# A change to a kernel

A Trainium2 kernel in raw Bass. Each change is traced through the code before it is run; then its result is given, and at the end why.

## The inputs

From the reference program:

~~~python
D_MODEL = 1024
BATCH = 1
SEQ = 512
DEPTH = 2
D_MIX = D_MODEL
D_FF = 4 * D_MODEL
NORM_EPS = 1e-5
SHORT_CONV = 4
ATT_HEAD_DIM = 64
ATT_Q_HEADS = (D_MIX // 2) // ATT_HEAD_DIM
ATT_KV_HEADS = ATT_Q_HEADS // 4
ATT_WINDOW = 128
ROPE_THETA = 500000.0
ROPE_DIM = ATT_HEAD_DIM // 4
ML_HEADS = 4
ML_V_DIM = (D_MIX // 2) // ML_HEADS
ML_QK_DIM = ML_V_DIM // 2
ML_CHUNK = 128
ML_NORM_EPS = 1e-6
SSM_HEAD_DIM = 64
SSM_HEADS = (D_MIX // 2) // SSM_HEAD_DIM
SSM_GROUPS = 2
SSM_STATE = 128
SSM_CHUNK = 128
RW_HEAD_DIM = 64
RW_HEADS = (D_MIX // 2) // RW_HEAD_DIM
RW_DECAY_LORA = 64
RW_AAA_LORA = 64
RW_GATE_LORA = 128
RW_LN_EPS = 64e-5
N_EVEN = (DEPTH + 1) // 2
N_ODD = DEPTH // 2
ATT_Q_W = ATT_Q_HEADS * ATT_HEAD_DIM
ATT_KV_W = ATT_KV_HEADS * ATT_HEAD_DIM
ML_QK_W = ML_HEADS * ML_QK_DIM
ML_V_W = ML_HEADS * ML_V_DIM
EVEN_IN = ATT_Q_W + 2 * ATT_KV_W + 2 * ML_QK_W + 2 * ML_V_W + 2 * ML_HEADS
EVEN_OUT = ATT_Q_W + ML_V_W
SSM_INNER = SSM_HEADS * SSM_HEAD_DIM
~~~

The reference program's inputs, by name, type and shape:

~~~text
x: float32 [1, 512, 1024]
mix_norm: float32 [2, 1024]
mlp_norm: float32 [2, 1024]
w_up: float32 [2, 1024, 4096]
w_down: float32 [2, 4096, 1024]
e_w_in: float32 [1, 1024, 2312]
e_w_out: float32 [1, 1024, 1024]
att_sinks: float32 [1, 8]
ml_conv_w: float32 [1, 4, 512]
ml_conv_b: float32 [1, 512]
ml_i_bias: float32 [1, 4]
ml_f_bias: float32 [1, 4]
ml_norm: float32 [1, 512]
o_w_in: float32 [1, 1024, 3336]
o_w_out: float32 [1, 1024, 1024]
ssm_conv_w: float32 [1, 4, 1024]
ssm_conv_b: float32 [1, 1024]
ssm_dt_bias: float32 [1, 8]
ssm_a_log: float32 [1, 8]
ssm_d: float32 [1, 8]
ssm_norm: float32 [1, 512]
rw_mu: float32 [1, 1792]
rw_w0: float32 [1, 512]
rw_w2: float32 [1, 64, 512]
rw_a0: float32 [1, 512]
rw_a2: float32 [1, 64, 512]
rw_g2: float32 [1, 128, 512]
rw_k_k: float32 [1, 512]
rw_k_a: float32 [1, 512]
rw_r_k: float32 [1, 8, 64]
rw_ln_w: float32 [1, 512]
rw_ln_b: float32 [1, 512]
final_norm: float32 [1024]
~~~

## The kernel

This version passes the check below. Parts that the changes do not touch are left out, as marked.

~~~python
from contextlib import ExitStack
import numpy as np
import concourse.bass as bass
from concourse import mybir
F32 = mybir.dt.float32
F32R = mybir.dt.float32r
ALU = mybir.AluOpType
ACT = mybir.ActivationFunctionType
AX = mybir.AxisListType
P = 128
T = 512
NT = T // P
D = 1024
KT = D // P
FF = 4096
SW = P
# ... lines 17 to 183 left out
    def low_merge(n):
        yield "d", n
        yield "t_low", n
    def products(n, *which):
        for i in which:
            yield "mats", n, i
    yield from products(0, 0)
    for n in range(NT):
        yield "rv_tok", n
    yield "p_low", 0
    yield from products(0, 1)
    for n in range(NT):
        yield "z_tok", n
    yield from low_merge(0)
    yield from products(0, 2, 3)
    yield from halves("p_high", 0)
    yield "rk_tok", 0
    yield "rb_tok", 0
    yield from halves("t_high", 0)
    for t in range(NT):
        yield "g_tok", t
    for n in range(NT):
        more = n + 1 < NT
        yield "rhs", n
        if more:
            yield from products(n + 1, 0)
        else:
            for f in range(4):
                yield "y_ssm", f
        yield "u", n
        if more:
            yield "p_low", n + 1
            yield from products(n + 1, 1)
        yield "y", n
        if more:
            yield from low_merge(n + 1)
            yield "s_rw", n
            yield "y_tok", n
            yield "rk_tok", n + 1
            yield "rb_tok", n + 1
            yield from halves("p_high", n + 1)
            yield from products(n + 1, 2, 3)
            yield from halves("t_high", n + 1)
        else:
            yield "y_tok", n
X_LAG = 2
STAGE_AT = 13056
ARENA = STAGE_AT + 2 * P
UP = [("m1", 0), ("m1", 1), ("m2", 0), ("m2", 1), ("m5", 0), ("m6", 0), ("m3", 0), ("m7", 0), ("m4", 0),
      ("m5", 1), ("m6", 1), ("m3", 1), ("m7", 1), ("m4", 1)]
U = {key: u for u, key in enumerate(UP)}
NUP = len(UP)
HT = T // 2
PLACES = ["A0", "A1", "B0", "B1", "C0", "C1", "E0", "E1"]
READS = {"m1": "A", "m2": "B", "m5": "A", "m6": "A", "m3": "E", "m7": "C", "m4": "A"}
DOWN_AT = ["B0", "E0", "C0", "A0", "B1", "E1", "C1", "A1"]
X_BANK, Z_BANK, V_BANK, D_BANK = 0, 2, 4, 6
BANK_OF = {"m1": X_BANK, "m6": X_BANK, "m7": X_BANK, "m5": Z_BANK, "m3": Z_BANK, "m2": V_BANK, "m4": V_BANK}
COPIES = [("m1", 0), ("m5", 0), ("m1", 1), ("m6", 0), ("m7", 0), ("m5", 1), ("m6", 1), ("m7", 1)]
QUARTERS = [("c11", 0), ("c11", 1), ("c12", 0), ("c22", 0), ("c21", 0), ("c12", 1), ("c22", 1), ("c21", 1)]
LOWS = [("c11", 0), ("c11", 1), ("c12", 0), ("c22", 0), ("c21", 0), ("c12", 1), ("c22", 1), ("c21", 1)]
POOL_SUMS = [("t1", 0), ("t3", 0), ("t1", 1), ("t3", 1)]
DVE_SUMS = [("t2", 0), ("t4", 0), ("t2", 1), ("t4", 1)]
SUM_OF = {"m5": "t1", "m6": "t2", "m7": "t3", "m4": "t4"}
DOWN_K = [0, 1, 2, 3, 6, 7, 4, 5]
PLAIN_AT = ["A0", "A1", "B0", "B1"]
def ups(i):
    return NUP if i else KT
def unit(layer, i, u):
    return layer * (2 * KT + 3 * (NUP + KT)) + (i and 2 * KT + (i - 1) * (NUP + KT)) + u
LAYER_UNITS = unit(1, 0, 0)
def pass_index(layer, i):
    return 3 * layer + i - 1
def cut_on_pool(i, u):
    return i == 0 or u >= NUP - 2
def place_name(i, u):
    if i == 0:
        return PLAIN_AT[u % 4]
    return READS[UP[u][0]] + str(UP[u][1]) if u < NUP else DOWN_AT[u - NUP]
LOADS = [(0, u, PLAIN_AT[u % 4]) for u in range(2 * KT)]
LOADS += [(1, "up", name) for name in ("A0", "C0", "E0", "A1", "B0", "C1", "E1", "B1")]
for _i in range(1, 4):
    LOADS += [(_i, NUP + j, DOWN_AT[j]) for j in range(KT)]
    if _i < 3:
        LOADS += [(_i + 1, "up", name) for name in DOWN_AT]
LOAD_COUNT = {}
_loads = {name: 0 for name in PLACES}
for _layer in range(2):
    for _i, _what, _name in LOADS:
        _loads[_name] += 1
        LOAD_COUNT[_layer, _i, _what if _what != "up" else _name] = _loads[_name]
CUT_COUNT = []
_counts = [0, 0]
for _layer in range(2):
    for _i in range(4):
        for _u in range(ups(_i) + KT):
            _on = cut_on_pool(_i, _u)
            _counts[_on] += PARTS if _on else 1
            CUT_COUNT.append((_on, _counts[_on]))
class Plan:
    def __init__(self):
        self.turns = [0] * NBANK
        self.at = {}
        self.next = 0
    def put(self, *key, bank=None, times=1):
        if bank is None:
            bank = self.next
            self.next = (self.next + 1) % NBANK
        assert key not in self.at, key
        self.at[key] = (bank, self.turns[bank])
        self.turns[bank] += times
def make_plan():
    plan = Plan()
    put = plan.put
    out_banks = [[0, 7, 5, 6, 1, 2, 3, 4], list(range(8))]
    turned_banks = [[1, 2, 3, 4], [4, 5, 6, 7]]
    def put_out(layer, j):
        put("out", layer, j, bank=out_banks[layer][j])
    def put_turned(layer, turned):
        for f in range(4):
            put(turned, f, bank=turned_banks[layer][f])
    for k in range(KT):
        put("hn", k)
    for layer in range(2):
# ... lines 308 to 391 left out
def trunk(nc, dram, out):
    PLAN = make_plan()
    with ExitStack() as ctx:
        def sb(name, width):
            return ctx.enter_context(nc.sbuf_tensor(name, [P, width], F32))
        def sem(name):
            return ctx.enter_context(nc.semaphore(name))
# ... lines 399 to 409 left out
        raw_all = sb("raw_w", RING * KT * SW)[:, :]
        raw_w = raw_all.rearrange("p (r k c) -> p r k c", r=RING, c=SW)
        raw_half = raw_all.rearrange("p (r k c) -> p r k c", r=RING, c=2 * SW)
        def sbr(stack, name, width):
            return stack.enter_context(nc.sbuf_tensor(name, [P, width], F32R))
        hi_all = sbr(ctx, "w_hi", CUT * KT * SW)[:, :]
        lo_all = sbr(ctx, "w_lo", CUT * KT * SW)[:, :]
        w_hi = hi_all.rearrange("p (r k c) -> p r k c", r=CUT, c=SW)
        w_lo = lo_all.rearrange("p (r k c) -> p r k c", r=CUT, c=SW)
        hi_half = hi_all.rearrange("p (r k c) -> p r k c", r=CUT, c=2 * SW)
        lo_half = lo_all.rearrange("p (r k c) -> p r k c", r=CUT, c=2 * SW)
# ... lines 421 to 424 left out
        with ExitStack() as inner:
            wx_hi = sbr(inner, "wx_hi", 2 * KT * SW)[:, :]
            wx_lo = sbr(inner, "wx_lo", 2 * KT * SW)[:, :]
# ... lines 428 to 434 left out
            hid_hi = sbr(inner, "hid_hi", KT * T)[:, :].rearrange("p (k t) -> p k t", t=T)
            hid_lo = sbr(inner, "hid_lo", KT * T)[:, :].rearrange("p (k t) -> p k t", t=T)
            d_lo = sbr(inner, "d_lo", 3 * 4 * HT)[:, :].rearrange("p (d k t) -> p d k t", d=3, t=HT)
        arena = sb("arena", ARENA)
        rms_t = sb("rms", T)[:, :]
        stage_t = sb("relu", 2 * (T + 4))
        relu_t = cut(stage_t, 0, 2, T)
        stage = cut(stage_t, 0, 2, T + 4)
        lora = sb("lora", 512 * 2)
        mask_r = sbr(ctx, "mask_r", 2 * P)
        h = cut(h_t, 0, KT, T)
        y_mix = cut(y_t, 0, KT, T)
        spare = cut(arena, 11264, 2, T)
        d_parts = cut(arena, 12288, 4, HT)
        def const(name):
            at, w = MAIN_AT[name]
            return main_t[:, at:at + w]
        ident, ones, upper, blocks = const("ident"), const("ones"), const("upper"), const("blocks")
        eps = const("eps")
        def col_a(name, i):
            return cols_t[:, A_AT[name] + i:A_AT[name] + i + 1]
        def col_b(name, i):
            return cols_t[:, A_N + B_AT[name] + i:A_N + B_AT[name] + i + 1]
        def row(name, width):
            return rows_t[:, R_AT[name]:R_AT[name] + width]
        def over(ap, axis, n):
            v = ap.unsqueeze(axis)
            shape = list(v.shape)
            shape[axis] = n
            return v.to_broadcast(shape)
        def h8(ap):
            return ap.rearrange("p (c d) -> p c d", d=64)
        bank_full = [sem(f"bank_full{b}") for b in range(NBANK)]
        bank_free = [sem(f"bank_free{b}") for b in range(NBANK)]
        w_full = [sem(f"w_full{r}") for r in range(RING)]
        w_high = sem("w_high")
        w_cut = sem("w_cut")
        x_in = [sem(f"x_in{n}") for n in range(NT)]
        gain_in = sem("gain_in")
        x_root = sem("x_root")
        x_normed = sem("x_normed")
        ident_in = sem("ident_in")
        main_in = sem("main_in")
        even_in = sem("even_in")
        stack_in = sem("stack_in")
        rows_in = sem("rows_in")
        lora_in = sem("lora_in")
        out_done = sem("out_done")
        dve_step = sem("dve_step")
        act_step = sem("act_step")
        stack_zero = sem("stack_zero")
        squared = sem("squared")
        rms_root = sem("rms_root")
        normed = sem("normed")
        summed = sem("summed")
        high = sem("high")
        hid_square, hid_high, hid_ready = sem("hid_square"), sem("hid_high"), sem("hid_ready")
        u_full = {name: sem(f"u_full_{name}") for name in PLACES}
        u_high = sem("u_high")
        u_cut_pool, u_cut_dve = sem("u_cut_pool"), sem("u_cut_dve")
        u_done = sem("u_done")
# ... lines 496 to 501 stand in the diff
        def free(eng, *key):
            b, turn = PLAN.at[key]
            if turn:
                eng.wait_ge(bank_free[b], turn)
            return ps[:, b, :]
        def full(eng, *key):
            b, turn = PLAN.at[key]
            eng.wait_ge(bank_full[b], turn + 1)
            return ps[:, b, :]
        def drained(eng, *key):
            b, turn = PLAN.at[key]
            eng.wait_ge(bank_free[b], turn + 1)
        def full_sem(*key):
            return bank_full[PLAN.at[key][0]]
        def free_sem(*key):
            return bank_free[PLAN.at[key][0]]
        base = {}
        n_slots = 0
        for layer in range(2):
            base["in", layer] = n_slots
            n_slots += len(EVEN_SLOTS if layer == 0 else ODD_SLOTS)
            base["out", layer] = n_slots
            n_slots += KT
            base["mlp", layer] = n_slots
        slot_use = []
        for layer in range(2):
            slot_use += [PLAN.at[key] for _, key in (EVEN_SLOTS if layer == 0 else ODD_SLOTS)]
            slot_use += [(None, 2 * layer + i) for i in range(2)]
            slot_use += [PLAN.at["out", layer, j] for j in (1, 3, 4, 5, 6, 7)]
        def place(layer, name):
            p = int(name[1])
            if name[0] in "AB":
                r = (base["mlp", layer] + 2 * (name[0] == "B") + p) % RING
                return raw_all[:, r * KT * SW:(r + 1) * KT * SW]
            y = 2 * p + (name[0] == "E")
            return y_t[:, y * KT * SW:(y + 1) * KT * SW]
        def cut_buffers(layer, i, u):
            r = (unit(layer, i, u) - unit(layer, 0, 0)) % 4
            if r < 2:
                hi, lo, at = wx_hi, wx_lo, r
            else:
                hi, lo, at = hi_all, lo_all, (base["mlp", layer] + r) % CUT
            s = slice(at * KT * SW, (at + 1) * KT * SW)
            return hi[:, s], lo[:, s]
        def unit_cut(eng, layer, i, u, part=PARTS):
            on_pool, count = CUT_COUNT[unit(layer, i, u)]
            if on_pool:
                eng.wait_ge(u_cut_pool, count - PARTS + part)
            else:
                eng.wait_ge(u_cut_dve, count)
        def unit_done(eng, layer, i, u):
            eng.wait_ge(u_done, unit(layer, i, u) + 1)
        def turn_of(table, layer, i, key):
            return len(table) * pass_index(layer, i) + table.index(key) + 1
        def hid_turn(layer, i, key):
            if i == 0:
                return 32 * layer + key + 1
            return 32 * layer + 8 * i + LOWS.index(key) + 1
        def loaded(eng, layer, i, u):
            name = place_name(i, u)
            eng.wait_ge(u_full[name], 16 * LOAD_COUNT[layer, i, u if i == 0 or u >= NUP else name])
# ... lines 563 to 572 left out
        w_in = [dram["e_w_in"][0], dram["o_w_in"][0]]
        w_out = [dram["e_w_out"][0], dram["o_w_out"][0]]
# ... lines 575 to 669 left out
        t1 = cut(late, 5120, 512)
# ... lines 671 to 697 left out
        S = {n: sem(n) for n in names}
        block = ctx.enter_context(nc.Block())
        @block.sync
        def _(sp):
            first = MAIN_AT["ones"][0]
            sp.dma_start(main_t[:, 0:first], dram["main_const"][:, 0:first]).then_inc(ident_in, 16)
            def load_x(n):
                sp.dma_start(x_tok_in[:, n, :], dram["x"][0, n * P:(n + 1) * P, :]).then_inc(x_in[n], 16)
            def load_constants():
                sp.dma_start(main_t[:, first:], dram["main_const"][:, first:]).then_inc(main_in, 16)
                sp.dma_start(even_t, dram["even_const"]).then_inc(even_in, 16)
                for name, n in ROWS:
                    sp.dma_start(row(name, n), dram[name][0:1, :].to_broadcast([P, n])).then_inc(rows_in, 16)
                sp.dma_start(wa2[0:64, :], dram["rw_w2"][0]).then_inc(lora_in, 16)
                sp.dma_start(wa2[64:128, :], dram["rw_a2"][0]).then_inc(lora_in, 16)
                sp.dma_start(g2, dram["rw_g2"][0]).then_inc(lora_in, 16)
            load_x(0)
            sp.dma_start(gain_row, dram["mix_norm"][0:1, :].to_broadcast([P, D])).then_inc(gain_in, 16)
# ... lines 716 to 721 left out
                    sp.wait_ge(w_cut, PARTS * (n - RING + 1))
                sp.dma_start(tile[:, n % RING], src).then_inc(w_full[n % RING], 16)
            for layer in range(2):
                for j, (c0, _) in enumerate(EVEN_SLOTS if layer == 0 else ODD_SLOTS):
                    load(base["in", layer] + j, w_in[layer][:, c0:c0 + SW].rearrange("(k p) c -> p k c", p=P))
                    if layer == 0 and j == 0:
                        load_x(2)
                        load_x(3)
                    if layer == 0 and j == 1:
                        load_constants()
                for i in range(4):
                    rows_, pair = i // 2 * 512, i % 2
                    load(base["out", layer] + i, w_out[layer][rows_:rows_ + 512, pair * 2 * SW:(pair + 1) * 2 * SW]
                         .rearrange("(k p) c -> p k c", p=P), raw_half)
                for j in range(4, KT):
                    load(base["out", layer] + j,
                         w_out[layer][:, j * SW:(j + 1) * SW].rearrange("(k p) c -> p k c", p=P))
                up = dram["w_up"][layer].rearrange("(k two p) c -> two p k c", two=2, p=P)
                down = dram["w_down"][layer].rearrange("(k p) c -> p k c", p=P)
                n0 = base["mlp", layer]
                def load_up(name, i):
                    row, col = {"A": (0, 0), "B": (1, 0), "C": (0, 1), "E": (1, 1)}[name[0]]
                    c0 = i * KT * SW + int(name[1]) * 512 + col * 256
                    sp.dma_start(place(layer, name).rearrange("p (k c) -> p k c", c=256), up[row][:, :, c0:c0 + 256]
                                 ).then_inc(u_full[name], 16)
                def load_tile(name, src):
                    sp.dma_start(place(layer, name).rearrange("p (k c) -> p k c", c=SW), src).then_inc(u_full[name], 16)
                def down_tile(i, j):
                    return down[:, i * KT:(i + 1) * KT, j * SW:(j + 1) * SW]
                def sum_made(sem_, table, i, key):
                    sp.wait_ge(sem_, turn_of(table, layer, i, key))
                whole_up = dram["w_up"][layer].rearrange("(k p) c -> p k c", p=P)
                for u in range(2 * KT):
                    if u < RING:
                        sp.wait_ge(w_cut, PARTS * (n0 - RING + u + 1))
                    else:
                        unit_cut(sp, layer, 0, u - RING)
                    load_tile(PLAIN_AT[u % 4], whole_up[:, :, u * SW:(u + 1) * SW] if u < KT else down_tile(0, u - KT))
                unit_cut(sp, layer, 0, 2 * KT - 4)
                load_up("A0", 1)
                if layer == 0:
                    sp.wait_ge(normed, KT + 4)
                else:
                    sp.wait_ge(S["y_rw_ready"], NT)
                load_up("C0", 1)
                load_up("E0", 1)
                unit_cut(sp, layer, 0, 2 * KT - 3)
                load_up("A1", 1)
                unit_cut(sp, layer, 0, 2 * KT - 2)
                load_up("B0", 1)
                load_up("C1", 1)
                sp.wait_ge(part_low, 5 * (layer + 1))
                load_up("E1", 1)
                unit_cut(sp, layer, 0, 2 * KT - 1)
                load_up("B1", 1)
                for i in range(1, 4):
                    for p in range(2):
                        unit_cut(sp, layer, i, U["m2", p])
                        sum_made(dve_sum, DVE_SUMS, i, ("t4", p))
                        load_tile(DOWN_AT[4 * p], down_tile(i, 4 * p))
                        unit_cut(sp, layer, i, U["m3", p])
                        sum_made(dve_sum, DVE_SUMS, i, ("t2", p))
                        sum_made(pool_sum, POOL_SUMS, i, ("t3", p))
                        load_tile(DOWN_AT[4 * p + 1], down_tile(i, 4 * p + 1))
                        unit_cut(sp, layer, i, U["m7", p])
                        load_tile(DOWN_AT[4 * p + 2], down_tile(i, 4 * p + 2))
                        unit_cut(sp, layer, i, U["m4", p])
                        load_tile(DOWN_AT[4 * p + 3], down_tile(i, 4 * p + 3))
                    if i < 3:
                        for j in range(KT):
                            unit_cut(sp, layer, i, NUP + j)
                            load_up(DOWN_AT[j], i + 1)
            for t in range(NT):
                for half, made in enumerate(("x_out", "x_out_right")):
                    sp.wait_ge(S[made], t + 1)
                    sp.dma_start(out[0, t * P:(t + 1) * P, half * 512:(half + 1) * 512],
                                 arena[:, t * D + half * 512:t * D + (half + 1) * 512]).then_inc(out_done, 16)
            sp.wait_ge(out_done, 16 * 2 * NT)
        @block.gpsimd
        def _(pool):
            n_stack = 0
            nc.gpsimd.memset(arena[:, STAGE_AT:STAGE_AT + 2 * P], 0.0).then_inc(stack_zero, 1)
            pool.wait_ge(stack_zero, 1)
            for tile, spec, at in ((arena[:, STAGE_AT:STAGE_AT + P], STACK_A, A_AT),
                                   (arena[:, STAGE_AT + P:STAGE_AT + 2 * P], STACK_B, B_AT)):
                for name, n in spec:
                    a = dram[name]
                    axes = " ".join("abcd"[:len(a.shape)])
                    flat = a.rearrange(axes + " -> (" + axes + ")") if len(a.shape) > 1 else a
                    pool.dma_start(tile[at[name]:at[name] + n, :], flat.rearrange("(n p) -> n p", p=P)
                                   ).then_inc(stack_in, 16)
                    n_stack += 1
            def low_part(n):
                step = KT // PARTS
                for q in range(PARTS):
                    ks = slice(q * step, (q + 1) * step)
                    nc.gpsimd.tensor_tensor(w_lo[:, n % CUT, ks], raw_w[:, n % RING, ks],
                                            w_hi[:, n % CUT, ks].bitcast(F32), ALU.subtract).then_inc(w_cut, 1)
            for layer in range(2):
                for n in range(base["in", layer], base["mlp", layer]):
                    pool.wait_ge(w_high, n + 1)
                    low_part(n)
                    if n == base["out", 0] + CUT - 1:
                        for t in range(1, NT):
                            pool.wait_ge(S["wi_made"], t)
                            nc.gpsimd.tensor_tensor(q_w[:, t - 1], q_w[:, t - 1], conv_out[:, 0:2, t * P:(t + 1) * P],
                                                    ALU.mult).then_inc(S["q_weighted"], 1)
                        pool.wait_ge(S["o_sig"], 1)
                        for t in range(NT):
                            nc.gpsimd.tensor_tensor(o_gate[:, t, :], o_gate[:, t, :], row("ml_norm", 512), ALU.mult
                                                    ).then_inc(S["o_gained"], 1)
                            if t < NT - 1:
                                pool.wait_ge(S["o_gained"], t + 1)
                                drained(pool, "num", t, 0)
                                drained(pool, "num", t, 1)
                                nc.gpsimd.tensor_tensor(o_gate[:, t, :], o_gate[:, t, :],
                                                        w_ml[:, t].rearrange("p h t -> p (h t)"), ALU.mult
                                                        ).then_inc(S["y_ml_gated"], 1)
                    if n == base["in", 1] + 24:
                        pool.wait_ge(S["inv_ready"], 1)
                        nc.gpsimd.memset(inv_t[0], 0.0).then_inc(S["inv_zero"], 1)
                    if n == base["out", 1] + CUT - 1:
                        full(pool, "rw", 11)
                        nc.gpsimd.memset(inv_dp, 0.0).then_inc(S["inv_zero"], 1)
                        pool.wait_ge(S["mixed"], 14)
                        nc.gpsimd.memset(inv_t[1], 0.0).then_inc(S["inv_zero"], 1)
                        drained(pool, "bonus")
                        for t in range(NT):
                            drained(pool, "g_tok", t)
                        for t in range(NT):
                            drained(pool, "rv_tok", t)
                            if t >= 2:
                                pool.wait_ge(S["y_rw_ready"], t - 1)
                            term = y_term[:, t % 2, :]
                            nc.gpsimd.tensor_tensor(h8(term), h8(v_tok[:, t, :]), over(bon[:, t, :], 2, 64), ALU.mult
                                                    ).then_inc(S["affine_step"], 1)
                            pool.wait_ge(S["affine_step"], 3 * t + 1)
                            nc.gpsimd.tensor_tensor(term, term, row("rw_ln_b", 512), ALU.add
                                                    ).then_inc(S["affine_step"], 1)
                            pool.wait_ge(S["affine_step"], 3 * t + 2)
                            nc.gpsimd.tensor_tensor(term, term, g_tok[:, t, :], ALU.mult
                                                    ).then_inc(S["affine_step"], 1)
                            pool.wait_ge(S["affine_step"], 3 * t + 3)
                            nc.gpsimd.tensor_tensor(g_tok[:, t, :], g_tok[:, t, :], row("rw_ln_w", 512), ALU.mult
                                                    ).then_inc(S["affine_made"], 1)
                            if t in (1, 2):
                                full(pool, "u", t - 1)
                                off = inv_t[t - 1].rearrange("p a (i b c) -> p a i b c", b=2, c=SUB)[:, :, :, 1, :]
                                nc.gpsimd.memset(off, 0.0).then_inc(S["inv_zero"], 1)
                def low_unit(i, u):
                    raw_, (hi_, lo_) = place(layer, place_name(i, u)), cut_buffers(layer, i, u)
                    pool.wait_ge(u_high, unit(layer, i, u) + 1)
                    for q in range(PARTS):
                        c = slice(q * 256, (q + 1) * 256)
                        nc.gpsimd.tensor_tensor(lo_[:, c], raw_[:, c], hi_[:, c].bitcast(F32), ALU.subtract
                                                ).then_inc(u_cut_pool, 1)
                def sum_first(i, p):
# ... lines 879 to 885 stand in the diff
                    nc.gpsimd.tensor_tensor(c_, c_, e_, ALU.add).then_inc(pool_sum, 1)
                for u in range(2 * KT):
                    low_unit(0, u)
                for i in range(1, 4):
                    sum_first(i, 0)
                    sum_third(i, 0)
                    sum_first(i, 1)
                    sum_third(i, 1)
                    for u in range(NUP - 2, NUP + KT):
                        low_unit(i, u)
        N_STACK = len(STACK_A) + len(STACK_B)
        stage_a, stage_b = arena[:, STAGE_AT:STAGE_AT + P], arena[:, STAGE_AT + P:STAGE_AT + 2 * P]
        @block.tensor
        def _(pe):
            mm = nc.tensor.matmul
            def close(ins, *key):
                ins.then_inc(full_sem(*key), 1)
            def turn(key, parts):
                o = free(pe, *key)
                for j, src in enumerate(parts):
                    ins = nc.tensor.transpose(o[:, j * P:(j + 1) * P], src, ident)
                close(ins, *key)
            def norm(i):
                o = free(pe, "norm", i)
                pe.wait_ge(summed, KT * i)
                close(mm(o, ones, rms_t, start=True, stop=True), "norm", i)
            def products(pairs):
                for k in range(KT):
                    o, (a_hi, a_lo), (b_hi, b_lo) = pairs(k)
                    mm(o, a_hi, b_hi, start=(k == 0), stop=False)
                    mm(o, a_hi, b_lo, start=False, stop=False)
                    ins = mm(o, a_lo, b_hi, start=False, stop=(k == KT - 1))
                return ins
            def feature_tile(o, slot, hi, lo, cut_by, before=None):
                def pairs(k):
                    if k % (KT // PARTS) == 0:
                        pe.wait_ge(w_cut, cut_by + (k // (KT // PARTS) + 1))
                    if before:
                        before(k)
                    return o, (w_hi[:, slot, k, :], w_lo[:, slot, k, :]), (hi[:, k, :], lo[:, k, :])
                return products(pairs)
            def operand_ready(phase):
                return lambda k: pe.wait_ge(normed, KT * phase + k + 1)
            def turn_x(k):
                turn(("x", k), [x_tok_in[:, t, k * P:(k + 1) * P] for t in range(NT)])
            def normed_beside_x(k):
                if k >= X_LAG:
                    turn_x(k - X_LAG)
                operand_ready(0)(k)
            def project_in(layer, j):
                n = base["in", layer] + j
                key = (EVEN_SLOTS if layer == 0 else ODD_SLOTS)[j][1]
                close(feature_tile(free(pe, *key), n % CUT, hn_hi, hn_lo, PARTS * n,
                                   before=None if j else normed_beside_x if layer == 0 else operand_ready(3)), *key)
            def turn_projected(key, buf):
                drained(pe, "f", *key)
                turn(key, [f_tile[:, buf, t * P:(t + 1) * P] for t in range(NT)])
            def half_tile(layer, j, upper_half):
                n = base["out", layer] + 2 * upper_half + j // 2
                o = bank(("out", layer, j)) if upper_half else free(pe, "out", layer, j)
                c = slice(j % 2 * SW, (j % 2 + 1) * SW)
                for q in range(4):
# ... lines 948 to 965 left out
            def mlp(layer):
                moving = {"m1": lambda k: (hn_hi[:, 2 * k, 0:HT], hn_lo[:, 2 * k, 0:HT]),
# ... lines 968 to 970 left out
                          "m5": lambda k: (d_hi[:, 0, k, :], d_lo[:, 0, k, :]),
                          "m6": lambda k: (d_hi[:, 1, k, :], d_lo[:, 1, k, :]),
                          "m3": lambda k: (d_hi[:, 2, k, :], d_lo[:, 2, k, :])}
                copied_first = {"m6": "m1", "m3": "m5", "m7": "m6"}
                def up_unit(i, u):
# ... lines 976 to 978 left out
                    if q in copied_first:
                        pe.wait_ge(copied, turn_of(COPIES, layer, i, (copied_first[q], p)))
# ... lines 981 to 984 left out
                    for k in range(4):
                        unit_cut(pe, layer, i, u, k + 1)
                        if i == 1 and k == 0 and q in ("m5", "m7"):
                            pe.wait_ge(part_low, 5 * layer + (4 if q == "m5" else 5))
                        x_hi, x_lo = moving[q](k)
                        for m in range(2):
                            om = o[:, m * HT:(m + 1) * HT]
                            a_hi, a_lo = hi_[:, k, m * P:(m + 1) * P], lo_[:, k, m * P:(m + 1) * P]
                            opens = q in ("m1", "m2", "m5", "m4") and k == 0 and m == 0
# ... lines 994 to 997 left out
                def plain_up(j):
                    hi_, lo_ = (v.rearrange("p (k c) -> p k c", c=SW) for v in cut_buffers(layer, 0, j))
# ... lines 1000 to 1010 left out
                def down_part(i, j, ks):
                    hi_, lo_ = (v.rearrange("p (k c) -> p k c", c=SW) for v in cut_buffers(layer, i, ups(i) + j))
# ... lines 1013 to 1485 left out
                mlp(layer)
            finish()
        @block.scalar
        def _(act):
            steps = [0]
            A = nc.scalar.activation
            def link(ins):
                steps[0] += 1
                ins.then_inc(act_step, 1)
                act.wait_ge(act_step, steps[0])
            def drain(dst, *key, src=None, scale=1.0):
                o = full(act, *key)
                A(dst, o if src is None else src, ACT.Copy, scale=scale).then_inc(free_sem(*key), 1)
            next_slot = [0]
            def high_part(n):
                A(w_hi[:, n % CUT], raw_w[:, n % RING], ACT.Copy).then_inc(w_high, 1)
            def cut_next():
                n = next_slot[0]
                if n == n_slots:
                    return
                next_slot[0] += 1
                act.wait_ge(w_full[n % RING], 16 * (n // RING + 1))
                if 0 <= n - base["in", 1] < CUT:
                    unit_done(act, 0, 3, NUP + 4 + n - base["in", 1])
                elif n >= CUT:
                    b, turn = slot_use[n - CUT]
                    act.wait_ge(S["half_done"] if b is None else bank_full[b], turn + 1)
                    act.wait_ge(w_cut, PARTS * (n - CUT + 1))
                high_part(n)
            def square(i, k):
                n = KT * (i - 1) + k
                if k >= 2:
                    act.wait_ge(summed, n - 1)
                A(relu_t[:, k % 2, :], h[:, k, :], ACT.Square).then_inc(squared, 1)
            def norm(i):
                o = full(act, "norm", i)
                if i == 2:
                    q = full(act, "norm_tok")
                A(rms_t, o, ACT.Sqrt, scale=1.0 / D, bias=eps[:, 0:1]).then_inc(free_sem("norm", i), 1)
                if i == 2:
                    A(token_rms, q[:, 0:NT], ACT.Sqrt, scale=1.0 / D, bias=eps[:, 0:1]).then_inc(free_sem("norm_tok"), 1)
            def token_root_mean(n):
                act.wait_ge(x_in[n], 16)
                link(A(h_t[:, n * D:(n + 1) * D], x_tok_in[:, n, :], ACT.Square, accum_out=x_rms[:, n:n + 1]))
                A(x_rms[:, n:n + 1], x_rms[:, n:n + 1], ACT.Sqrt, scale=1.0 / D, bias=eps[:, 0:1]).then_inc(x_root, 1)
            def cut_turned(turned):
                cut_next()
                if turned == "y_rw":
                    full(act, turned, 3)
                for f in range(4):
                    o = full(act, turned, f)
                    A(hid_hi[:, 4 + f, :], o, ACT.Copy).then_inc(high, 1)
                cut_next()
            def high_gained(gain, j):
                k = j % KT
                A(hn_hi[:, k, :], h[:, k, :], ACT.Copy, scale=col_a(gain, j)).then_inc(high, 1)
            def high_unit(layer, i, u):
                g = unit(layer, i, u)
                if i or u >= 4:
                    act.wait_ge(u_done, g - 3)
                q, p = UP[u] if i and u < NUP else (None, None)
                if q in ("m5", "m7"):
                    act.wait_ge(pool_sum, turn_of(POOL_SUMS, layer, i, (SUM_OF[q], p)))
                elif q in ("m6", "m4"):
                    act.wait_ge(dve_sum, turn_of(DVE_SUMS, layer, i, (SUM_OF[q], p)))
                else:
                    loaded(act, layer, i, u)
                A(cut_buffers(layer, i, u)[0], place(layer, place_name(i, u)), ACT.Copy).then_inc(u_high, 1)
            def project_out(layer):
                n0 = base["mlp", layer]
                for k in range(KT):
                    if k in (1, 3, 4, 5):
                        cut_next()
                    if k in (5, 6):
                        high_unit(layer, 0, k - 5)
                    drained(act, "out", layer, k)
                    high_gained("mlp_norm", 8 * layer + k)
                    if k == KT - 1:
                        full(act, "out", layer, 6)
                        act.wait_ge(w_cut, PARTS * (n0 - 1))
                        high_unit(layer, 0, 2)
                    square(2 * layer + 1, k)
            def mlp(layer):
                n0 = base["mlp", layer]
                def hidden_whole(j):
                    t, n = relu_t[:, j % 2, :], hid_turn(layer, 0, j)
                    act.wait_ge(relued, n)
                    A(t, t, ACT.Square).then_inc(hid_square, 1)
                    act.wait_ge(hid_square, n)
                    A(hid_hi[:, j, :], t, ACT.Copy).then_inc(hid_high, 1)
                def gain_pair(pair):
                    if pair:
                        act.wait_ge(parted, 4 * layer + pair)
                    for k in (2 * pair, 2 * pair + 1):
                        A(spare[:, k % 2, :], h[:, k, :], ACT.Copy, scale=col_a("mlp_norm", 8 * layer + k)
                          ).then_inc(gained, 1)
                def part_high_of(pair):
                    act.wait_ge(parted, 4 * layer + pair + 1)
                    A(d_hi[:, :, pair, :], d_parts[:, 1:4, :], ACT.Copy).then_inc(part_high, 1)
                def copy(i, q, p):
                    dst, waits = {"m1": (relu_t[:, 0, :], "c11"), "m6": (relu_t[:, 1, :], "c12"),
                                  "m5": (spare[:, 1, :], "c22"), "m7": (spare[:, 0, :], "c21")}[q]
                    unit_done(act, layer, i, U[q, p])
                    if p:
                        act.wait_ge(hid_ready, hid_turn(layer, i, (waits, 0)))
                    elif i == 1:
                        act.wait_ge(hid_ready, hid_turn(layer, 0, KT - 1))
                    else:
                        act.wait_ge(hid_ready, hid_turn(layer, i - 1, (waits, 1)))
                    A(dst, ps[:, BANK_OF[q] + p, :], ACT.Copy).then_inc(copied, 1)
                def hidden(i, c, p):
                    t = quarter_tile(c)
                    n = hid_turn(layer, i, (c, p))
                    act.wait_ge(relued, n)
                    A(t, t, ACT.Square).then_inc(hid_square, 1)
                    act.wait_ge(hid_square, n)
                    A(quarter(hid_hi, c, p), t, ACT.Copy).then_inc(hid_high, 1)
                for u in range(KT):
                    if u == 0:
                        full(act, "out", layer, KT - 1)
                        act.wait_ge(w_cut, PARTS * n0)
                    high_unit(layer, 0, u + 3)
                    if u == 0:
                        norm(2 * layer + 1)
# ... lines 1610 to 1614 left out
                for u in range(KT + 3, 2 * KT):
                    high_unit(layer, 0, u)
                    if u == KT + 3:
                        act.wait_ge(parted, 4 * layer + 4)
                        unit_done(act, layer, 0, KT - 1)
                        A(hn_hi[:, 0:KT:2, HT:T], place(layer, "E1").rearrange("p (k t) -> p k t", t=HT), ACT.Copy
# ... lines 1621 to 1623 left out
                for i in range(1, 4):
# ... lines 1625 to 1630 left out
                    copy(i, "m5", 0)
# ... lines 1632 to 1642 left out
                    copy(i, "m5", 1)
# ... lines 1644 to 1686 left out
            for item in even_front():
# ... lines 1688 to 1752 left out
                elif kind == "q_exp":
# ... lines 1754 to 1763 left out
                    act.sem_inc(S["wi_made"], 1)
# ... lines 1765 to 2006 left out
        def _(dve):
# ... lines 2008 to 2027 left out
            def low_turned(layer, turned):
                for f in range(4):
                    full(dve, turned, f)
                for f in range(4):
                    low_first(layer, 4 + f, bank((turned, f)))
                    dve.wait_ge(normed, KT * (3 * layer + 1) + 4 + f + 1)
                    dve.sem_inc(free_sem(turned, f), 1)
# ... lines 2035 to 2047 left out
            def mlp(layer):
# ... lines 2049 to 2058 left out
                def part(pair):
# ... lines 2060 to 2063 left out
                    third = place(layer, "E1").rearrange("p (k t) -> p k t", t=HT)
# ... lines 2065 to 2073 left out
                def third_low():
                    dve.wait_ge(part_high, 5 * layer + 5)
                    V.tensor_tensor(hn_lo[:, 0:KT:2, HT:T], place(layer, "E1").rearrange("p (k t) -> p k t", t=HT),
                                    hn_hi[:, 0:KT:2, HT:T].bitcast(F32), ALU.subtract).then_inc(part_low, 1)
                def low_unit(i, u):
                    dve.wait_ge(u_high, unit(layer, i, u) + 1)
                    hi_, lo_ = cut_buffers(layer, i, u)
                    V.tensor_tensor(lo_, place(layer, place_name(i, u)), hi_.bitcast(F32), ALU.subtract
                                    ).then_inc(u_cut_dve, 1)
                def sum_second(i, p):
                    a_, e_ = place(layer, f"A{p}"), place(layer, f"E{p}")
                    dve.wait_ge(u_full[f"E{p}"], 16 * LOAD_COUNT[layer, i, f"E{p}"])
                    V.tensor_tensor(a_, a_, e_, ALU.add).then_inc(dve_sum, 1)
                def sum_fourth(i, p):
                    a_, b_ = place(layer, f"A{p}"), place(layer, f"B{p}")
                    dve.wait_ge(u_full[f"B{p}"], 16 * LOAD_COUNT[layer, i, f"B{p}"])
                    V.tensor_tensor(a_, a_, b_, ALU.add).then_inc(dve_sum, 1)
                def quarter_of(i, c, p):
# ... lines 2092 to 2097 left out
                    dve.wait_ge(copied, turn_of(COPIES, layer, i, (copy_of, p)))
# ... lines 2099 to 2108 left out
                    dve.wait_ge(quartered, turn_of(QUARTERS, layer, i, (c, p)))
# ... lines 2110 to 2195 left out
            for k in range(KT):
# ... lines 2197 to 2200 left out
                dve.sem_inc(free_sem("hn", k), 1)
# ... lines 2202 to 2261 left out
            def weight_exponents(n):
# ... lines 2263 to 2269 left out
                else:
                    ins.then_inc(free_sem("m_row", n), 1)
                    drained(dve, "m_row", n)
                    dve.sem_inc(S["wl_ready"], 1)
# ... lines 2274 to 2336 left out
            dve.sem_inc(S["k_scaled"], 1)
            full(dve, "att", 7)
            def ml_weights(n):
# ... lines 2340 to 2350 left out
                dve.sem_inc(S["qkw_ready"], 1)
                if n < NT - 1:
# ... lines 2353 to 2364 left out
                    dve.sem_inc(S["c_ready"], 1)
# ... lines 2366 to 2582 left out
            def ssd_back(n):
# ... lines 2584 to 2595 left out
                if n < NT - 1:
# ... lines 2597 to 2604 left out
                    dve.sem_inc(S["s_new"], 1)
# ... lines 2606 to 2612 left out
            dve.sem_inc(S["inv_ready"], 1)
# ... lines 2614 to 2639 left out
            def ln_stats(n):
# ... lines 2641 to 2645 left out
                link(V.tensor_tensor(t1, y_rw[:, n, :], y_rw[:, n, :], ALU.mult))
                V.tensor_reduce(lnv[:, n, :], h8(t1), AX.X, ALU.add).then_inc(S["ln2_var"], 1)
# ... lines 2648 to 2674 left out
            def state_step(n):
# ... lines 2676 to 2689 left out
                dve.sem_inc(S["s_rw_ready"], 1)
# ... lines 2691 to 2708 left out
            for n in range(NT):
# ... lines 2710 to 2714 left out
                if n == NT - 1:
                    for f in range(4):
                        full(dve, "y_ssm", f)
                    for f in range(4):
                        low_first(1, f, bank(("y_ssm", f)))
                        dve.wait_ge(normed, KT * 4 + f + 1)
                        dve.sem_inc(free_sem("y_ssm", f), 1)
# ... lines 2722 to 2747 left out
PARAMS = ["x", "w_up", "w_down", "e_w_in", "e_w_out", "o_w_in", "o_w_out", "rw_w2", "rw_a2", "rw_g2"]
def kernel(**inputs):
# ... lines 2750 to 2752 left out
    arrays, dram = {}, {}
# ... lines 2754 to 2757 left out
    for name, a in data.items():
        arrays[f"in_{name}"] = a
        dram[name] = nc.dram_tensor(f"in_{name}", a.shape, mybir.dt.from_np(a.dtype), kind="ExternalInput").ap()
    out = nc.dram_tensor("out_0", (1, T, D), F32, kind="ExternalOutput").ap()
    trunk(nc, dram, out)
    r = run_bass_kernel_spmd(nc, [arrays], core_ids=[0])
    return r.results[0]["out_0"]
~~~

## The check

Each version is built for the chip and then run in the instruction-level simulator with its race detector on. The run must end, and the outputs must be finite and agree with the reference within bounds. A version can fail by a data race, a semaphore race, a deadlock, NaN or inf, wrong values, a read of memory that it has not written, or a refusal by the build. The simulator fills memory that was never written with NaN and refuses most reads of bytes that still belong to an earlier tile.

## Change 1, to the kernel above

~~~diff
--- before.py
+++ after.py
@@ -496,6 +496,7 @@
         pool_sum, dve_sum = sem("pool_sum"), sem("dve_sum")
         copied, quartered, relued = sem("copied"), sem("quartered"), sem("relued")
         added = sem("added")
+        acc_done = sem("acc_done")
         gained, parted, part_high, part_low = sem("gained"), sem("d_parted"), sem("part_high"), sem("part_low")
         def bank(key):
             return ps[:, PLAN.at[key][0], :]
@@ -879,7 +880,12 @@
                     a_, c_ = place(layer, f"A{p}"), place(layer, f"C{p}")
                     unit_cut(pool, layer, i, U["m1", p])
                     pool.wait_ge(u_full[f"C{p}"], 16 * LOAD_COUNT[layer, i, f"C{p}"])
-                    nc.gpsimd.tensor_tensor(a_, a_, c_, ALU.add).then_inc(pool_sum, 1)
+                    up12 = dram["w_up"][layer].rearrange("(k two p) c -> two p k c", two=2, p=P)[0]
+                    c0 = i * KT * SW + p * 512 + 256
+                    pool.dma_start(a_.rearrange("p (k c) -> p k c", c=256), up12[:, :, c0:c0 + 256], accum_op=ALU.add
+                                   ).then_inc(acc_done, 16)
+                    pool.wait_ge(acc_done, 16 * (2 * (3 * layer + i - 1) + p + 1))
+                    pool.sem_inc(pool_sum, 1)
                 def sum_third(i, p):
                     c_, e_ = place(layer, f"C{p}"), place(layer, f"E{p}")
                     pool.wait_ge(u_full[f"E{p}"], 16 * LOAD_COUNT[layer, i, f"E{p}"])
~~~

### Trace

1. The hunks in order.
   - Hunk 1 adds the semaphore `acc_done`.
   - Hunk 2, in `sum_first(i, p)` on the GpSimd queue, replaces the add `a_ = a_ + c_`, whose completion raised `pool_sum`. The new lines are a DMA with `accum_op=ALU.add` from `w_up` into `a_`, a wait on `acc_done`, and `pool.sem_inc(pool_sum, 1)`. It touches places A0 and A1, `w_up` in DRAM, `acc_done` and `pool_sum`.

2. Are source and shape right? `load_up` maps "C" to row 0, col 1, so c0 = i*1024 + p*512 + 256. The new c0 is the same and `[0]` selects row 0. For i=1, p=0 the columns are 1280..1535; for i=3, p=1 they are 3840..4095, inside 4096. Source is [128, 4, 256], and `a_` is 1024 wide, viewed as [128, 4, 256]. Both are fp32, with 1 KiB runs. The sum equals A + C elementwise, so values agree.

3. Is the operand legal? The Trainium skill's DMA page ties accumulate to SWDGE, issued from GpSimd, which this is. The destination names each element once. No PSUM is involved.

4. Is A protected around the read-modify-write? The page warns that another access between the read and write can be lost. The load of A is observed by ACT through `loaded`, then `u_high`, then DVE's `low_unit`, then `unit_cut(pool, layer, i, U["m1", p])`, so both m1 readers have finished. The next reader, m5, waits in `high_unit` for `pool_sum` at `turn_of(POOL_SUMS, ..., ("t1", p))`. SP refills A only after `unit_cut(sp, layer, i, U["m4", p])`. The ordering of DVE's t2 call sits in left-out lines; its m5 cut itself follows `u_high`. The accesses close if the `pool_sum` counts mean what they say.

5. Are `acc_done` counts right? The wait is 16*(2*(3*layer+i-1)+p+1): 16 and 32 for i=1, layer 0; 96 for i=3, p=1; 112 for layer 1, i=1, p=0; last 192. One DMA is in flight at a time, since the wait follows each. The full multiple of 16 means landed, so `acc_done` closes.

6. Does dropping the C read unorder anything? C is now read and written by `sum_third`, which waits for E; the retained wait on `u_full` for C precedes it on the queue. Nothing opens.

7. Does `pool_sum` still count in table order? `POOL_SUMS` is t1/0, t3/0, t1/1, t3/1. For layer 0, i=1 the targets are 1, 2, 3, 4. The t3 increments remain attached: `nc.gpsimd.tensor_tensor(c_, c_, e_, ALU.add).then_inc(pool_sum, 1)`. The t1 increments are now sequencer instructions.
   - t1/0: the wait for 16 passes and `sem_inc` makes 1. t3/0 is issued later, so it cannot be first.
   - t3/0 is dispatched; its increment comes when the add completes. The sequencer goes on to `sum_first(1, 1)`: wait for m1/1's cut, wait for C1's load, DMA, wait `acc_done` ≥ 32, `sem_inc`.

8. Does any of those waits cover t3/0's completion? m1/1 is unit index 1, cut by DVE before any unit that needs t3. C1's load is issued by SP before `B1`, with no t3 wait. `acc_done` reports only the DMA, which touches A1 and has no dependency on C0. Before the change, two engine adds on one queue incremented in order; now one is a sequencer instruction. The PSUM page states that a sequencer instruction waits only for earlier instructions to be dispatched, not complete. The code itself shows that a Pool DMA is not taken as ordered after Pool compute: `pool.wait_ge(stack_zero, 1)` stands between the memset and the `dma_start`. Likewise `low_turned` waits `normed` before its `sem_inc`.

9. Consequence: value 2 can be t1/0 plus t1/1 while t3/0 is unfinished. ACT's `high_unit` for m7/0 waits for turn 2, and SP's `sum_made(pool_sum, POOL_SUMS, i, ("t3", p))` with p=0 does the same before refilling E0. Different increments can meet either wait. In time, the DMA's roughly 2 µs probably hides this, and m7/0 is queued behind m5, m6 and m3, so values would likely stay right; the ordering is still absent.

10. Is the pair t3/1 → next pass's t1/0 also open? Between them `low_unit(i, NUP-2)` waits `u_high` for m7/1 or later units, and m7/1's high part waits for turn 4, so t3/1 is complete. That pair closes. t1/1 → t3/1 closes by issue order, as in step 7.

11. Weighing: data, counts, shapes and legality close. The open place is the `sem_inc` of t1/1 against the attached increment of t3/0, met first in layer 0, i=1. The forecast is a semaphore race on `pool_sum`. The doubt is whether the detector takes the Pool DMA as ordered behind the preceding Pool add; if it does, the version passes.

Verdict before the run: it fails with a semaphore race (chance of passing: 36 in 100).

### Result

The version failed with a semaphore race.

~~~text
SemaphoreRace: Activation (I-10903) waits for semaphore $159 pool_sum >= 2, which can be met by Pool (I-759) (incremented it to 2) and also by Pool (I-759) (incremented it to 2), Pool (I-764) (incremented it to 3), Pool (I-766) (incremented it to 4): on hardware the wait may pass after either.
~~~

## Trying a fix

Steps 7 to 9 found this. Pool I-759 is the t3/0 add bringing pool_sum to 2, I-764 the t1/1 `sem_inc` to 3, I-766 the t3/1 add to 4. Activation I-10903 needs t3/0, so Pool must observe turn 2 before that `sem_inc`.

~~~diff
--- before.py
+++ after.py
@@ -886,4 +886,6 @@
                                    ).then_inc(acc_done, 16)
                     pool.wait_ge(acc_done, 16 * (2 * (3 * layer + i - 1) + p + 1))
+                    if p:
+                        pool.wait_ge(pool_sum, turn_of(POOL_SUMS, layer, i, ("t3", 0)))
                     pool.sem_inc(pool_sum, 1)
                 def sum_third(i, p):
~~~

The wait needs 2 in the first pass and 4 more in each later one. It puts t1/1's increment, and t3/1's after it, behind t3/0's completion. Step 10 already closes the passage into the next pass. The t3/0 add was issued earlier and needs nothing from t1/1, so no deadlock follows. The remaining risk is a hidden race of the accumulating DMA with an access to A in a left-out line; the printed waits appear to exclude it. Chance of passing: 86 in 100.

The patched version passed the check.

The run confirms that one wait before the t1/1 `sem_inc` removes the race and uncovers no second fault; the patched version was not run on a chip. It cures the fault and keeps the accumulating DMA. Pool gives up only running ahead past an unfinished t3/0 add. The forecast's view on races with A guesses at left-out lines, such as the callers of `sum_second` and `sum_fourth`.

## Why change 1 failed

A wait for a count is safe from an increment that it did not count, but that could stand in for one that it did, only if that increment is ordered after the wait or after the increments counted; t1/1's was ordered after neither. The Trainium skill's PSUM page gives the reason: a sequencer instruction waits only for earlier ones to be dispatched. Before the change, each `pool_sum` increment hung on a Pool add in one FIFO queue. Whether ACT would read a half-made sum on a chip is not run.

The trace in hindsight. Steps 7 to 9 decided it, and the step 5 targets and the columns of step 2 hold when recounted. Step 8's remark that C1 is loaded before `B1` fits only i=1: in later passes `DOWN_AT` puts B1 first. The order is still missing there, since the printed t3 waits in front of those loads belong to the pass before. The result settles step 11's doubt: the detector does not take the `sem_inc` after the DMA as ordered behind the preceding Pool add. The pass of the patched version agrees with step 10, since t1/0 was given no wait of its own. Step 4 rested partly on left-out lines for DVE's t2 call. Step 9's guess that the values would likely stay right is not run.

To carry over. When an engine instruction's completion increment on a shared counter is replaced by a wait and a `sem_inc`, check against each wait on that semaphore that does not count the new increment: where it could stand in for an increment that the wait counts, the `sem_inc` must be ordered after that wait or after all the increments that the wait counts. Otherwise it can stand in for one of them.
